# One hybrid layer: attention beside gated causal convolution, then squared-ReLU feed-forward

A Trainium2 kernel in Tile, and a series of changes to it. Each change is traced through the code, then its result is given.

Weights stream from HBM through `raw` and are split into `hi` and `lo` parts, and the tensor engine forms three products per block mostly into the two `mm` slots of `pmain`. The first convolution groups multiply unsplit fp32 words against `xg`; later groups use the split, normalised `xa`. `tick()` runs about once per weight load during tracing: it calls what `later` scheduled for that tick, then removes convolution taps from `fillers` at `rate[0]` per tick, so this work lies between matmuls. Attention output goes to blocks 0 to 7 of `ma` and the normalised convolution to blocks 8 to 15, which the output projection then consumes; the feed-forward follows. Semaphores come from tracked tile accesses, and a tile gets its slot at its first write, in traced order within a tag.

## The inputs

The reference program's inputs, by name, type and shape:

~~~text
x: float32 [1, 256, 2048]
g_mix_pre: float32 [1, 2048]
w_in: float32 [1, 2048, 5120]
b_glu: float32 [1, 2048]
w_dw: float32 [1, 31, 1024]
b_dw: float32 [1, 1024]
ln_conv_g: float32 [1, 1024]
ln_conv_b: float32 [1, 1024]
w_out: float32 [1, 2048, 2048]
g_mix_post: float32 [1, 2048]
g_ffn_pre: float32 [1, 2048]
w_ff1: float32 [1, 2048, 8192]
w_ff2: float32 [1, 8192, 2048]
g_ffn_post: float32 [1, 2048]
~~~

## The kernel

This version passes the check below.

~~~python
from collections import deque
from contextlib import ExitStack
from functools import partial
import concourse.bass as bass
import concourse.tile as tile
from concourse import mybir
from concourse.masks import make_identity
from concourse._compat import with_exitstack
F32 = mybir.dt.float32
F32R = mybir.dt.float32r
BF16 = mybir.dt.bfloat16
AF = mybir.ActivationFunctionType
ALU = mybir.AluOpType
AX = mybir.AxisListType
P = 128
S = 256
NT = S // P
D = 2048
KD = D // P
AW = 1024
NH = 8
HD = 128
CC = 1024
GC = CC // P
CW = 31
PAD = CW - 1
FF = 8192
G = 512
CH = 1024
RMS_EPS = 1e-6
LN_EPS = 1e-5
MASKED = -1e36
@with_exitstack
def tile_hybrid_layer(
    ctx: ExitStack,
    tc: tile.TileContext,
    x: bass.AP,
    xt: bass.AP,
    vecs: bass.AP,
    weights: bass.AP,
    g_mix_post: bass.AP,
    g_ffn_post: bass.AP,
    out: bass.AP,
):
    nc = tc.nc
    x2, out2 = x[0], out[0]
    const = ctx.enter_context(tc.tile_pool(name="const", bufs=1))
    wpool = ctx.enter_context(tc.tile_pool(name="wpool", bufs=1))
    apool = ctx.enter_context(tc.tile_pool(name="apool", bufs=1))
    stat = ctx.enter_context(tc.tile_pool(name="stat", bufs=2))
    pmain = ctx.enter_context(tc.tile_pool(name="pmain", bufs=2, space=bass.MemoryType.PSUM))
    paux = ctx.enter_context(tc.tile_pool(name="paux", bufs=4, space=bass.MemoryType.PSUM))
    ones = const.tile([P, P], F32, name="ones")
    nc.vector.memset(ones, 1.0)
    eps4 = const.tile([P, 1], F32, name="eps4")
    nc.vector.memset(eps4, 4.0 * RMS_EPS)
    warm = const.tile([P, 1], F32, name="warm")
    nc.scalar.activation(warm, eps4, AF.Sigmoid)
    ph2 = None
    def aux(name):
        return paux.tile([P, G], F32, tag="aux", name=name)
    for _ in range(WARM):
        nc.tensor.matmul(aux("warm")[:, :P], ones, ones, start=True, stop=True)
    def acc():
        return pmain.tile([P, 2, G], F32, tag="mm", name="mm")
    due = {}
    fillers = deque()
    rate, credit = [RATE[0]], [0]
    clock = [0]
    def later(n, fn, *args):
        due.setdefault(clock[0] + n, deque()).append((fn, args))
    def tick():
        clock[0] += 1
        for fn, args in due.pop(clock[0], ()):
            fn(*args)
        credit[0] = min(credit[0] + rate[0], len(fillers))
        while credit[0] >= 1:
            credit[0] -= 1
            fillers.popleft()()
    low_engines = [(nc.vector,)]
    chunks = [0]
    words = [0]
    def load_raw(nk, width):
        n = nk * width
        chunk, at = divmod(words[0], CH)
        words[0] += n
        raw = wpool.tile([P, CH], F32, tag="raw", name="raw", bufs=RAW_BUFS)
        tc.keep_in_program_order(nc.sync.dma_start(raw[:, :n], weights[chunk, :, at:at + n]))
        return raw[:, :n]
    def load_w(nk, width):
        n = nk * width
        def view(t):
            return t[:, :n].rearrange("p (k c) -> p k c", k=nk)
        raw = load_raw(nk, width)
        hi = wpool.tile([P, CH], F32R, tag="whi", name="whi", bufs=SPLIT_BUFS)
        lo = wpool.tile([P, CH], F32R, tag="wlo", name="wlo", bufs=SPLIT_BUFS)
        nc.scalar.activation(hi[:, :n], raw, AF.Copy)
        chunks[0] += 1
        low_engines[0][chunks[0] % len(low_engines[0])].tensor_sub(lo[:, :n], raw, hi[:, :n].bitcast(F32))
        return view(hi), view(lo)
    def mm_rows(ps, a, ak, t, wh, wl, nk, first, last, pin=False):
        tok = slice(t * P, (t + 1) * P)
        for j in range(nk):
            h, l = a[:, ak + j, 0, tok], a[:, ak + j, 1, tok]
            m = nc.tensor.matmul(ps, h, wh[:, j, :], start=first and j == 0, stop=False)
            if pin and j == 0:
                tc.keep_in_program_order(m)
            nc.tensor.matmul(ps, h, wl[:, j, :], start=False, stop=False)
            nc.tensor.matmul(ps, l, wh[:, j, :], start=False, stop=last and j == nk - 1)
    def group_rows(a, ak0, nk, stagger=0, on_first=None, during=(), on_half=None):
        ps = acc()
        pt = [ps[:, t, :] for t in range(NT)]
        if on_half:
            pt[1] = [aux("half")[:, :S] for _ in range(2)]
        elif stagger:
            pt[1] = acc()[:, 1, :]
        def second(half, ak, wh, wl, first, last):
            cs = slice(half * S, (half + 1) * S)
            mm_rows(pt[1][half], a, ak, 1, wh[:, :, cs], wl[:, :, cs], 2, first, last)
        held = []
        for k in range(0, nk, 2):
            wh, wl = load_w(2, G)
            first, last = k == 0, k == nk - 2
            mm_rows(pt[0], a, ak0 + k, 0, wh, wl, 2, first, last)
            if k >= nk - 2 * stagger:
                held.append((ak0 + k, wh, wl, first, last))
            elif on_half:
                for half in range(2):
                    second(half, ak0 + k, wh, wl, first, last)
            else:
                mm_rows(pt[1], a, ak0 + k, 1, wh, wl, 2, first, last)
            if not (last and held):
                tick()
        if held:
            on_first(pt[0])
        if on_half:
            for half in range(2):
                for args in held:
                    second(half, *args)
                on_half(half, pt[1][half])
        elif held:
            for n, (ak, wh, wl, first, last) in enumerate(held):
                mm_rows(pt[1], a, ak, 1, wh, wl, 2, first, last, pin=True)
                if n < len(during):
                    during[n]()
                tick()
        return pt[1] if stagger else ps
    def mm_cols(ps, a, ak, wh, wl, nk, first, last, tok=slice(0, S), low=True, pin=False):
        for j in range(nk):
            for b in range(2):
                o = ps[:, b, :].rearrange("p (h s) -> p h s", h=2)
                cs = slice(b * P, (b + 1) * P)
                st, en = first and j == 0, last and j == nk - 1
                def with_low():
                    if low:
                        nc.tensor.matmul(o[:, 0, :], wl[:, j, cs], a[:, ak + j, 0, :],
                                         start=False, stop=False)
                if en:
                    with_low()
                m = nc.tensor.matmul(o[:, :, tok], wh[:, j, cs], a[:, ak + j, :, tok], start=st, stop=en)
                if pin and j == 0 and b == 0:
                    tc.keep_in_program_order(m)
                if not en:
                    with_low()
    def group_cols(a):
        ps = acc()
        for c in range(KD // 4):
            mm_cols(ps, a, 4 * c, *load_w(4, 2 * P), 4, c == 0, c == KD // 4 - 1)
            tick()
        return ps
    def mm_words(ps, a, ak, nk, first, last):
        w = load_raw(nk, 2 * P).rearrange("p (k c) -> p k c", k=nk)
        for j in range(nk):
            for b in range(2):
                nc.tensor.matmul(ps[:, b, :S], w[:, j, b * P:(b + 1) * P], a[:, ak + j, :],
                                 start=first and j == 0, stop=last and j == nk - 1)
    def group_words(a):
        ps = acc()
        for c in range(KD // 4):
            mm_words(ps, a, 4 * c, 4, c == 0, c == KD // 4 - 1)
            tick()
        return ps[:, :, :S]
    def first_cols(a, during, done):
        ps, held = (acc(), acc()), []
        per = KD // 4
        for n in range(2 * per):
            g, c = divmod(n, per)
            args = (ps[g], a, 4 * c, *load_w(4, 2 * P), 4, c == 0, c == per - 1)
            if n < len(during):
                mm_cols(*args[:-1], False, tok=slice(0, P), low=False)
                during[n]()
                held.append(args)
            if n < len(during) - 1:
                continue
            for args in (held if n < len(during) else (args,)):
                if n < len(during):
                    mm_cols(*args[:-2], False, args[-1], tok=slice(P, S), pin=True)
                else:
                    mm_cols(*args)
                if args[0] is ps[0] and args[-1]:
                    done(ps[0])
                tick()
        return ps[1]
    def merged(pool, ps, z=None, scale=1.0):
        tb = pool.tile([P, 2, S], F32, tag="tb", name="tb", bufs=2)
        nc.scalar.activation(tb, ps[:, :, S:], AF.Copy, scale=scale)
        if z is None:
            z = pool.tile([P, 2, S], F32, tag="z", name="z", bufs=4 if pool is ph2 else 2)
        nc.vector.scalar_tensor_tensor(z, ps[:, :, :S], scale, tb, op0=ALU.mult, op1=ALU.add)
        return z
    def over(a, n):
        return a[:, None, :].to_broadcast([P, n, S])
    def rsqrt_row(ss, prev4, name):
        v4 = stat.tile([P, 1], F32, name=f"v4_{name}")
        nc.vector.tensor_scalar(v4, ss, -4.0 / D, prev4, op0=ALU.mult, op1=ALU.subtract)
        y = stat.tile([P, 1], F32, name=f"y_{name}")
        nc.scalar.activation(y, ss, AF.Sqrt, scale=4.0 / D, bias=prev4)
        nc.vector.reciprocal(y, y)
        t = stat.tile([P, 1], F32, name=f"t_{name}")
        nc.vector.tensor_scalar(t, v4, y, y, op0=ALU.mult, op1=ALU.mult)
        r = stat.tile([P, 1], F32, name=f"r_{name}")
        nc.vector.tensor_scalar(r, t, 3.0, y, op0=ALU.add, op1=ALU.mult)
        return r
    def sums_before(cols, n, name):
        s = stat.tile([P, 1], F32, name=f"sb_{name}")
        nc.vector.reduce_sum(s, cols[:, :n], axis=AX.X)
        p4 = stat.tile([P, 1], F32, name=f"p4_{name}")
        nc.vector.tensor_scalar(p4, s, 4.0 / D, 4.0 * RMS_EPS, op0=ALU.mult, op1=ALU.add)
        return p4
    def square_sum(dst, src):
        junk = stat.tile([P, G], BF16, name="junk", bufs=1)
        nc.scalar.activation(junk[:, :src.shape[-1]], src, AF.Square, accum_out=dst)
    def token_rows(rs, dst):
        p = aux("prow")
        for t in range(NT):
            nc.tensor.transpose(p[:, t * P:(t + 1) * P], rs[t].to_broadcast([P, P]), ident)
        nc.vector.tensor_copy(dst, p[:, :S])
    cols = const.tile([P, NVEC], F32, name="cols")
    ident = const.tile([P, P], F32, name="ident")
    make_identity(nc, ident)
    def col(name, j):
        return cols[:, VEC_AT[name] + j:VEC_AT[name] + j + 1]
    def tap_col(g, k):
        return col("taps", g * CW + k)
    last_hi = [None]
    def high(dst, kb, src, gain, tok):
        last_hi[0] = nc.scalar.activation(dst[:, kb, 0, tok], src, AF.Copy, scale=gain)
    def low(dst, kb, src, gain, tok):
        nc.vector.scalar_tensor_tensor(dst[:, kb, 1, tok], src, gain,
                                       dst[:, kb, 0, tok].bitcast(F32),
                                       op0=ALU.mult, op1=ALU.subtract)
    xa = apool.tile([P, KD, 2, S], F32R, tag="a", name="xa")
    p1 = ExitStack()
    ph1 = p1.enter_context(tc.tile_pool(name="ph1", bufs=1))
    xg = ph1.tile([P, KD, S], F32, tag="ma", name="xg")
    def x_piece(k0, nk):
        at, to = KD + k0 * S if k0 else 0, KD + (k0 + nk) * S
        tc.keep_in_program_order(nc.sync.dma_start(xraw[:, at:to], xt[:, at:to]))
        v = xraw[:, to - nk * S:to].rearrange("p (k s) -> p k s", k=nk)
        for j in range(nk):
            nc.vector.tensor_scalar_mul(xg[:, k0 + j, :], v[:, j, :], xraw[:, k0 + j:k0 + j + 1])
        sq = ph1.tile([P, 4, S], F32, tag=("v", "pT")[k0 // 4 % 2], name="xsq", bufs=2)
        nc.gpsimd.tensor_mul(sq[:, :nk, :], v, v)
        n = nk
        while n > 1:
            n //= 2
            nc.gpsimd.tensor_add(sq[:, :n, :], sq[:, :n, :], sq[:, n:2 * n, :])
        if k0:
            nc.gpsimd.tensor_add(totx, totx, sq[:, 0, :])
        else:
            nc.gpsimd.tensor_copy(totx, sq[:, 0, :])
    Rx = const.tile([P, S], F32, name="Rx")
    r_x = []
    def lnt(name):
        return ph1.tile([P, S], F32, tag="lnt", name=name, bufs=4)
    totx = lnt("totx")
    def x_columns():
        p = aux("pss")
        for t in range(NT):
            nc.tensor.matmul(p[:, t:t + 1], totx[:, t * P:(t + 1) * P], ones[:, :1], start=True, stop=True)
        for t in range(NT):
            ss = stat.tile([P, 1], F32, name="ssx")
            nc.vector.tensor_copy(ss, p[:, t:t + 1])
            r_x.append(rsqrt_row(ss, eps4, f"x{t}"))
    dist = const.tile([P, 3 * P], F32, name="dist")
    def distances():
        for n, at in ((1, 0), (2, P)):
            tc.keep_in_program_order(
                nc.gpsimd.iota(dist[:, at:at + n * P], pattern=[[1, n * P]], base=-at,
                               channel_multiplier=-1, allow_small_or_imprecise_dtypes=True))
        dmask = ph1.tile([P, 3 * P], F32, tag="sc", name="dmask", bufs=2)
        nc.gpsimd.tensor_scalar(dmask, dist, 0.0, MASKED, op0=ALU.is_gt, op1=ALU.mult)
        nc.gpsimd.tensor_add(dist, dist, dmask)
    def first_groups():
        ps = (acc(), acc())
        z = [ph1.tile([P, 2, S], F32, tag="z", name="z", bufs=2) for _ in range(2)]
        k = 0
        for nk in FIRST:
            x_piece(k, nk)
            for g in range(2):
                mm_words(ps[g], xg, k, nk, k == 0, k + nk == KD)
                tick()
                if k + nk == KD:
                    nc.scalar.activation(z[g], ps[g][:, :, :S], AF.Copy)
            k += nk
        return z
    def split(dst, kb, n, src):
        hi = dst[:, kb:kb + n, 0, :]
        nc.scalar.activation(hi, src, AF.Copy)
        nc.vector.tensor_sub(dst[:, kb:kb + n, 1, :], src, hi.bitcast(F32))
    def split_x():
        token_rows(r_x, Rx)
        for k in range(0, KD, 4):
            xn = ph1.tile([P, 4, S], F32, tag="v", name="xn", bufs=2)
            nc.vector.tensor_mul(xn, xg[:, k:k + 4, :], over(Rx, 4))
            split(xa, k, 4, xn)
    def tap_work(g):
        yp = []
        def first():
            yp.append(aux("yp").rearrange("p (b s) -> p b s", b=2))
            for b in range(2):
                nc.scalar.activation(yp[0][:, b, :], hpad[:, g + b, :S], AF.Identity,
                                     scale=tap_col(g + b, 0), bias=col("bdw", g + b))
        def tap(b, k):
            nc.vector.scalar_tensor_tensor(yp[0][:, b, :], hpad[:, g + b, k:k + S], tap_col(g + b, k),
                                           yp[0][:, b, :], op0=ALU.mult, op1=ALU.add)
        def done():
            nc.scalar.activation(y[:, g:g + 2, :], yp[0], AF.Copy)
        fillers.insert(max(0, len(fillers) - AHEAD), first)
        fillers.extend(partial(tap, b, k) for b in range(2) for k in range(1, CW))
        fillers.append(done)
    def gate_out(z, g):
        sig = ph1.tile([P, 2, S], F32, tag="sig", name="sig")
        for b in range(2):
            nc.scalar.activation(sig[:, b, :], z[:, b, :], AF.Sigmoid, bias=col("bglu", GC + g + b))
        return sig
    def value_out(z, g, sig):
        for b in range(2):
            nc.vector.scalar_tensor_tensor(hpad[:, g + b, PAD:], z[:, b, :], col("bglu", g + b),
                                           sig[:, b, :], op0=ALU.add, op1=ALU.mult)
        tap_work(g)
    def glu(zg, zv, g):
        for z in (zg, zv):
            nc.gpsimd.tensor_mul(z, z, over(Rx, 2))
        value_out(zv, g, gate_out(zg, g))
    xraw = apool.tile([P, GC * (2 * S + PAD)], F32, tag="yx", name="xraw")
    zg, zv = first_groups()
    tc.keep_in_program_order(nc.sync.dma_start(cols, vecs))
    x_columns()
    later(1, split_x)
    distances()
    yx = apool.tile([P, GC * (2 * S + PAD)], F32, tag="yx", name="yx")
    hpad = yx[:, :GC * (S + PAD)].rearrange("p (g s) -> p g s", g=GC)
    y = yx[:, GC * (S + PAD):].rearrange("p (g s) -> p g s", g=GC)
    nc.gpsimd.memset(hpad[:, :, :PAD], 0.0)
    later(2, glu, zg, zv, 0)
    ps = group_words(xg)
    z = ph1.tile([P, 2, S], F32, tag="z", name="z", bufs=2)
    nc.vector.tensor_mul(z, ps, over(Rx, 2))
    low_engines[0], rate[0] = (nc.gpsimd,), RATE[1]
    for i in range(1, 4):
        sig = gate_out(z if i == 1 else merged(ph1, group_cols(xa)), 2 * i)
        value_out(merged(ph1, group_cols(xa)), 2 * i, sig)
    low_engines[0], rate[0] = (nc.vector, nc.gpsimd), RATE[2]
    def head_cols(ps, scale, tag):
        return merged(ph1, ps, ph1.tile([P, 2, S], F32, tag=tag, name=tag), scale)
    def scores(pair, qT, kT, pT):
        sc = ph1.tile([P, 2, 3 * P], F32, tag="sc", name="sc", bufs=2)
        mx = stat.tile([P, 2, 2], F32, name="mx")
        sm = stat.tile([P, 2, 2], F32, name="sm")
        for h in range(2):
            p = aux("psc")
            nc.tensor.matmul(p[:, :P], qT[:, h, :P], kT[:, h, :P], start=True, stop=True)
            nc.tensor.matmul(p[:, P:3 * P], qT[:, h, P:], kT[:, h, :], start=True, stop=True)
            slope = 2.0 ** (-8.0 * (2 * pair + h + 1) / NH)
            nc.vector.scalar_tensor_tensor(sc[:, h, :], dist, slope, p[:, :3 * P],
                                           op0=ALU.mult, op1=ALU.add)
        nc.vector.reduce_max(mx[:, :, 0], sc[:, :, :P], axis=AX.X)
        nc.vector.reduce_max(mx[:, :, 1], sc[:, :, P:], axis=AX.X)
        nc.vector.tensor_scalar_mul(mx, mx, -1.0)
        parts = [(h, t, sc[:, h, :P] if t == 0 else sc[:, h, P:]) for h in range(2) for t in range(NT)]
        for h, t, s in parts:
            nc.scalar.activation(s, s, AF.Exp, bias=mx[:, h, t:t + 1], accum_out=sm[:, h, t:t + 1])
        nc.vector.reciprocal(sm, sm)
        for h, t, s in parts:
            nc.vector.tensor_scalar_mul(s, s, sm[:, h, t:t + 1])
        later(3, weights_t, sc, pT)
    def weights_t(sc, pT):
        for h in range(2):
            p = aux("ppt")
            for j in range(3):
                nc.tensor.transpose(p[:, j * P:(j + 1) * P], sc[:, h, j * P:(j + 1) * P], ident)
            nc.scalar.activation(pT[:, h, :], p[:, :3 * P], AF.Copy)
    def values(half, pTs, v):
        for b in range(2):
            p = aux("pav").rearrange("p (j s) -> p j s", j=2)
            for j in range(2):
                h = 2 * b + j
                hs = slice(h * HD, (h + 1) * HD)
                nc.tensor.matmul(p[:, j, :], v[:, 0, hs], pTs[b][:, j, :2 * P], start=True, stop=False)
                nc.tensor.matmul(p[:, j, P:], v[:, 1, hs], pTs[b][:, j, 2 * P:], start=False, stop=True)
            split(ma, 4 * half + 2 * b, 2, p)
    def channel_mean(src, name):
        tot = lnt(f"tot_{name}")
        nc.vector.reduce_sum(tot, src.rearrange("p g s -> p s g"), axis=AX.X)
        p = aux(f"pm_{name}")
        nc.tensor.matmul(p[:, :S], ones, tot, start=True, stop=True)
        return p[:, :S]
    ysq = hpad[:, :, :S]
    def ln_1():
        mu = lnt("mu")
        nc.vector.tensor_scalar_mul(mu, channel_mean(y, "mu"), 1.0 / CC)
        nc.vector.tensor_sub(y, y, over(mu, GC))
        nc.scalar.activation(ysq, y, AF.Square)
    def ln_2():
        var = channel_mean(ysq, "var")
        v1 = lnt("v1")
        nc.vector.tensor_scalar(v1, var, 1.0 / CC, LN_EPS, op0=ALU.mult, op1=ALU.add)
        rs = lnt("rs")
        nc.scalar.activation(rs, v1, AF.Sqrt)
        nc.vector.reciprocal(rs, rs)
        tn = lnt("tn")
        nc.vector.tensor_mul(tn, rs, rs)
        nc.vector.tensor_mul(tn, tn, v1)
        nc.vector.tensor_scalar(tn, tn, -0.5, 1.5, op0=ALU.mult, op1=ALU.add)
        nc.vector.tensor_mul(rs, rs, tn)
        nc.vector.tensor_mul(y, y, over(rs, GC))
        for g in range(GC):
            last = nc.scalar.activation(ysq[:, g, :], y[:, g, :], AF.Silu,
                                        bias=col("lnb", g), scale=col("lng", g))
        with tc.issue_after(last.ins):
            nc.scalar.activation(warm, eps4, AF.Sqrt)
        for b in range(4):
            split(ma, GC + 2 * b, 2, ysq[:, 2 * b:2 * b + 2, :])
    def ln_when_ready():
        if fillers:
            later(1, ln_when_ready)
        else:
            low_engines[0] = (nc.vector,)
            ln_1()
            later(4, ln_2)
    ma = ph1.tile([P, KD, 2, S], F32R, tag="ma", name="ma")
    for half in range(2):
        pTs = []
        for b in range(2):
            qT = head_cols(group_cols(xa), HD ** -0.5, "qT")
            kT = head_cols(group_cols(xa), 1.0, "kT")
            pT = ph1.tile([P, 2, 3 * P], F32, tag="pT", name="pT", bufs=2)
            pTs.append(pT)
            later(3, scores, 2 * half + b, qT, kT, pT)
        if half:
            later(1, ln_when_ready)
        ps = group_rows(xa, 0, KD)
        v = ph1.tile([P, NT, G], F32, tag="v", name="v", bufs=2)
        nc.scalar.activation(v, ps, AF.Copy)
        later(1, values, half, pTs, v)
    gains = [ph1.tile([P, G], F32, tag=tag, name="gains") for tag in ("qT", "kT", "sig")]
    gains.append(ph1.tile([P, G], F32, tag="z", name="gains", bufs=2))
    for n in range(4):
        nc.gpsimd.dma_start(gains[n], g_mix_post[:, n * G:(n + 1) * G].to_broadcast([P, G]))
    part = []
    for c in range(3):
        ps = group_rows(ma, 0, NH)
        pc = ph1.tile([P, NT, G], F32, tag="v" if c < 2 else "pT", name="part", bufs=2)
        nc.scalar.activation(pc, ps, AF.Copy)
        part.append(pc)
    mg = ph1.tile([P, NT, G], F32, tag="pT", name="mg", bufs=2)
    xs = apool.tile([P, NT, D], F32, tag="yx", name="xs")
    nc.gpsimd.dma_start(xs, x2.rearrange("(t p) d -> p t d", p=P))
    ssq = [stat.tile([P, 4], F32, name=f"ssq{t}") for t in range(NT)]
    for c in range(3):
        ps = group_rows(ma, NH, GC)
        pc = part[c]
        nc.vector.tensor_add(pc, ps, pc)
        for t in range(NT):
            square_sum(ssq[t][:, c:c + 1], pc[:, t, :])
            nc.gpsimd.tensor_mul(pc[:, t, :], pc[:, t, :], gains[c])
    part.append(mg)
    p4m = [None] * NT
    ha = apool.tile([P, KD, 2, S], F32R, tag="a", name="ha")
    r_f = [None] * NT
    def mix_scale(t, ps):
        square_sum(ssq[t][:, 3:4], ps)
        r = rsqrt_row(ssq[t][:, 3:4], p4m[t], f"m{t}")
        for c in range(3):
            hidden(t, r, c)
        tc.keep_in_program_order(nc.vector.tensor_mul(mg[:, t, :], ps, gains[3]))
        hidden(t, r, 3)
    def hidden(t, r, c):
        hs = xs[:, t, c * G:(c + 1) * G]
        nc.vector.scalar_tensor_tensor(hs, part[c][:, t, :], r, hs, op0=ALU.mult, op1=ALU.add)
    def hidden_t(t, c):
        tok = slice(t * P, (t + 1) * P)
        pt = aux("pt")
        blocks = [(kb, pt[:, j * P:(j + 1) * P], col("gffn", kb))
                  for j, kb in enumerate(range(4 * c, 4 * c + 4))]
        for kb, src, gain in blocks:
            nc.tensor.transpose(src, xs[:, t, kb * P:(kb + 1) * P], ident)
        for kb, src, gain in blocks:
            high(ha, kb, src, gain, tok)
        for kb, src, gain in blocks:
            low(ha, kb, src, gain, tok)
    def hidden_scale(t):
        ss = stat.tile([P, 4], F32, name="ssh")
        with tc.issue_after(last_hi[0].ins):
            for c in range(4):
                square_sum(ss[:, c:c + 1], xs[:, t, c * G:(c + 1) * G])
        tot = stat.tile([P, 1], F32, name="toth")
        nc.vector.reduce_sum(tot, ss, axis=AX.X)
        r_f[t] = rsqrt_row(tot, eps4, f"h{t}")
    def before_last():
        for t in range(NT):
            p4m[t] = sums_before(ssq[t], 3, f"m{t}")
    later(2, before_last)
    def turned(t, *cs):
        return lambda: [hidden_t(t, c) for c in cs]
    ps1 = group_rows(ma, 0, KD, stagger=HOLD, on_first=lambda ps: mix_scale(0, ps),
                     during=[turned(0, *cs) for cs in TURN_FIRST])
    with tc.high_priority():
        mix_scale(1, ps1)
    Rf = const.tile([P, S], F32, name="Rf")
    NQ = 4
    QF = FF // NQ
    KQ = QF // P
    ssf = [stat.tile([P, 5], F32, name=f"ssf{t}") for t in range(NT)]
    p4f = [None] * NT
    def relu_squared(z, ua, kb):
        t = ph2.tile([P, 2, S], F32, name="rl", bufs=2)
        nc.vector.scalar_tensor_tensor(t, z, 0.0, over(Rf, 2), op0=ALU.max, op1=ALU.mult)
        nc.scalar.activation(ua[:, kb:kb + 2, 0, :], t, AF.Square)
        nc.gpsimd.tensor_mul(t, t, t)
        nc.vector.tensor_sub(ua[:, kb:kb + 2, 1, :], t, ua[:, kb:kb + 2, 0, :].bitcast(F32))
    low_engines[0] = (nc.gpsimd,)
    clock_1 = clock[0]
    later(5, hidden_scale, 0)
    later(6, hidden_scale, 1)
    later(8, token_rows, r_f, Rf)
    ps_first = []
    def first_done(ps):
        nonlocal ph2, gbc_ffn, fp
        p1.close()
        ph2 = ctx.enter_context(tc.tile_pool(name="ph2", bufs=1))
        gbc_ffn = ph2.tile([P, D], F32, name="gbc_ffn")
        nc.gpsimd.dma_start(gbc_ffn, g_ffn_post.to_broadcast([P, D]))
        fp = ph2.tile([P, NT, D], F32, name="fp")
        ps_first.append(merged(ph2, ps))
    gbc_ffn = fp = None
    ps_b = first_cols(ha, [turned(1, *cs) for cs in TURN_SECOND], first_done)
    ps_first.append(merged(ph2, ps_b))
    low_engines[0] = (nc.vector,)
    def out_part(t, ps, at, n, i):
        fc = fp[:, t, at:at + n]
        nc.vector.tensor_add(fc, ps, fc)
        square_sum(ssf[t][:, i:i + 1], fc)
        nc.gpsimd.tensor_mul(fc, fc, gbc_ffn[:, at:at + n])
    def out_scale(t, i):
        r = rsqrt_row(ssf[t][:, i:i + 1], p4f[t], f"f{t}")
        for a, b in OUT:
            cs = slice(a, b)
            nc.vector.scalar_tensor_tensor(fp[:, t, cs], fp[:, t, cs], r, xs[:, t, cs],
                                           op0=ALU.mult, op1=ALU.add)
            nc.sync.dma_start(out2[t * P:(t + 1) * P, cs], fp[:, t, cs])
    def before_out(t, n):
        p4f[t] = sums_before(ssf[t], n, f"f{t}")
    def out_first(ps):
        out_part(0, ps, 3 * G, G, 3)
        out_scale(0, 3)
    def out_half(half, ps):
        out_part(1, ps, 3 * G + half * S, S, 3 + half)
        if half:
            out_scale(1, 4)
        else:
            before_out(1, 4)
    for q in range(NQ):
        ua = ph2.tile([P, KQ, 2, S], F32R, tag="ua", name="ua")
        for c in range(QF // (2 * P)):
            if q or c > 2:
                relu_squared(merged(ph2, group_cols(ha)), ua, 2 * c)
                continue
            z = ps_first[c] if c < 2 else merged(ph2, group_cols(ha))
            later(max(1, clock_1 + AFTER_SCALE[c] - clock[0]), relu_squared, z, ua, 2 * c)
        for c in range(4):
            end = q == NQ - 1
            fc = fp[:, :, c * G:(c + 1) * G]
            if end and c == 3:
                later(1, before_out, 0, 3)
                group_rows(ua, 0, KQ, stagger=HOLD, on_first=out_first, on_half=out_half)
                continue
            ps = group_rows(ua, 0, KQ)
            if q == 0:
                nc.scalar.activation(fc, ps, AF.Copy)
                continue
            nc.vector.tensor_add(fc, ps, fc)
            if end:
                for t in range(NT):
                    square_sum(ssf[t][:, c:c + 1], fc[:, t, :])
                    nc.gpsimd.tensor_mul(fc[:, t, :], fc[:, t, :], gbc_ffn[:, c * G:(c + 1) * G])
WARM = 6
RAW_BUFS = 4
SPLIT_BUFS = 7
FIRST = (1, 1, 2, 2, 2, 2, 2, 2, 2)
RATE = (2, 5.5, 3)
AHEAD = 8
HOLD = 6
TURN_FIRST = ((), (0,), (1,), (2,), (3,))
TURN_SECOND = ((), (), (), (0,), (1,), (2, 3))
AFTER_SCALE = (9, 10, 13)
OUT = ((0, 256), (256, 512), (512, 1024), (1024, 1536), (1536, 1792), (1792, 2048))
_VECS = (("gffn", KD), ("bglu", 2 * GC), ("bdw", GC), ("lng", GC), ("lnb", GC),
         ("taps", GC * CW))
VEC_AT = {n: sum(c for _, c in _VECS[:i]) for i, (n, _) in enumerate(_VECS)}
NVEC = sum(c for _, c in _VECS)
def _layout(i):
    import numpy as np
    def block(w, k0, nk, c0, width):
        n = CH // width
        b = w[k0 * P:(k0 + nk) * P, c0:c0 + width].reshape(nk // n, n, P, width)
        return b.transpose(0, 2, 1, 3).reshape(nk // n, P, CH)
    w_in, w_out, w_ff1, w_ff2 = (np.asarray(i[n])[0] for n in ("w_in", "w_out", "w_ff1", "w_ff2"))
    W = 2 * P
    b = []
    cs = [slice(3 * AW + s * CC, 3 * AW + s * CC + W) for s in (1, 0)]
    at, first = 0, []
    for nk in FIRST:
        for c in cs:
            rows = w_in[at * P:(at + nk) * P, c].reshape(nk, P, W)
            first.append(rows.transpose(1, 0, 2).reshape(P, nk * W))
        at += nk
    b.append(np.concatenate(first, axis=1).reshape(P, -1, CH).transpose(1, 0, 2))
    for g in range(1, 4):
        b += [block(w_in, 0, KD, 3 * AW + CC + g * W, W), block(w_in, 0, KD, 3 * AW + g * W, W)]
    for h in range(2):
        for p in range(2):
            b += [block(w_in, 0, KD, s * AW + h * G + p * W, W) for s in range(2)]
        b.append(block(w_in, 0, KD, 2 * AW + h * G, G))
    b += [block(w_out, k0, NH, c * G, G) for k0 in (0, NH) for c in range(3)]
    b.append(block(w_out, 0, KD, 3 * G, G))
    for q in range(4):
        b += [block(w_ff1, 0, KD, q * D + c * W, W) for c in range(D // W)]
        b += [block(w_ff2, q * KD, KD, c * G, G) for c in range(4)]
    def columns(v):
        return np.asarray(v).reshape(-1, P).T
    taps = np.asarray(i["w_dw"])[0].reshape(CW, GC, P).transpose(2, 1, 0).reshape(P, GC * CW)
    vecs = [columns(i[n]) for n in ("g_ffn_pre", "b_glu", "b_dw", "ln_conv_g", "ln_conv_b")]
    x = np.asarray(i["x"])
    return {
        "x": x,
        "xt": np.concatenate([columns(i["g_mix_pre"]),
                              x[0].T.reshape(KD, P, S).transpose(1, 0, 2).reshape(P, KD * S)], axis=1),
        "vecs": np.concatenate(vecs + [taps], axis=1),
        "weights": np.concatenate(b),
        "g_mix_post": np.asarray(i["g_mix_post"]),
        "g_ffn_post": np.asarray(i["g_ffn_post"]),
    }
def kernel(**inputs):
    import numpy as _np
    import concourse.bacc as _bacc
    import concourse.tile as _tile
    from concourse import mybir as _mybir
    from concourse.bass_utils import run_bass_kernel_spmd as _run
    nc = _bacc.Bacc("TRN2", target_bir_lowering=False, num_devices=1)
    arrays, args = {}, []
    for name, a in _layout(inputs).items():
        a = _np.ascontiguousarray(a)
        arrays[f"in_{name}_dram"] = a
        args.append(nc.dram_tensor(f"in_{name}_dram", a.shape, _mybir.dt.from_np(a.dtype),
                                   kind="ExternalInput").ap())
    args.append(nc.dram_tensor("out_0_dram", (1, S, D), F32, kind="ExternalOutput").ap())
    with _tile.TileContext(nc, schedule_with_timeline_sim=True) as tc:
        tile_hybrid_layer(tc, *args)
    r = _run(nc, [arrays], core_ids=[0])
    return r.results[0]["out_0_dram"]
~~~

## The check

Each version is built for the chip and then run in the instruction-level simulator with its race detector on. The run must end, and the outputs must be finite and agree with the reference within bounds. A version can fail by a data race (a PSUM bank conflict among them), a semaphore race, a deadlock, NaN or inf, wrong values, a read of memory that it has not written, or a refusal by the build. The simulator fills memory that was never written with NaN and refuses most reads of bytes that still belong to an earlier tile. Tile gives a tile its slot at its first write; tiles of one tag take their slots in the order in which the code first writes them, while other ready work may be reordered; a deadlock over slots is found when the kernel is built.

## Change 1, to the kernel above

~~~diff
--- before.py
+++ after.py
@@ -147,21 +147,20 @@
         return pt[1] if stagger else ps
     def mm_cols(ps, a, ak, wh, wl, nk, first, last, tok=slice(0, S), low=True, pin=False):
         for j in range(nk):
-            for b in range(2):
+            st, en = first and j == 0, last and j == nk - 1
+            def with_high(b):
                 o = ps[:, b, :].rearrange("p (h s) -> p h s", h=2)
-                cs = slice(b * P, (b + 1) * P)
-                st, en = first and j == 0, last and j == nk - 1
-                def with_low():
-                    if low:
-                        nc.tensor.matmul(o[:, 0, :], wl[:, j, cs], a[:, ak + j, 0, :],
-                                         start=False, stop=False)
-                if en:
-                    with_low()
-                m = nc.tensor.matmul(o[:, :, tok], wh[:, j, cs], a[:, ak + j, :, tok], start=st, stop=en)
+                m = nc.tensor.matmul(o[:, :, tok], wh[:, j, b * P:(b + 1) * P], a[:, ak + j, :, tok],
+                                     start=st, stop=en)
                 if pin and j == 0 and b == 0:
                     tc.keep_in_program_order(m)
-                if not en:
-                    with_low()
+            def with_low(b):
+                if low:
+                    nc.tensor.matmul(ps[:, b, :S], wl[:, j, b * P:(b + 1) * P], a[:, ak + j, 0, :],
+                                     start=False, stop=False)
+            for fn in ((with_low, with_high) if en else (with_high, with_low)):
+                fn(0)
+                fn(1)
     def group_cols(a):
         ps = acc()
         for c in range(KD // 4):
@@ -361,7 +360,7 @@
     for i in range(1, 4):
         sig = gate_out(z if i == 1 else merged(ph1, group_cols(xa)), 2 * i)
         value_out(merged(ph1, group_cols(xa)), 2 * i, sig)
-    low_engines[0], rate[0] = (nc.vector, nc.gpsimd), RATE[2]
+    low_engines[0], rate[0] = (nc.vector, nc.gpsimd, nc.gpsimd), RATE[2]
     def head_cols(ps, scale, tag):
         return merged(ph1, ps, ph1.tile([P, 2, S], F32, tag=tag, name=tag), scale)
     def scores(pair, qT, kT, pT):
@@ -383,7 +382,7 @@
             nc.scalar.activation(s, s, AF.Exp, bias=mx[:, h, t:t + 1], accum_out=sm[:, h, t:t + 1])
         nc.vector.reciprocal(sm, sm)
         for h, t, s in parts:
-            nc.vector.tensor_scalar_mul(s, s, sm[:, h, t:t + 1])
+            nc.scalar.activation(s, s, AF.Copy, scale=sm[:, h, t:t + 1])
         later(3, weights_t, sc, pT)
     def weights_t(sc, pT):
         for h in range(2):
@@ -599,7 +598,7 @@
 RAW_BUFS = 4
 SPLIT_BUFS = 7
 FIRST = (1, 1, 2, 2, 2, 2, 2, 2, 2)
-RATE = (2, 5.5, 3)
+RATE = (2, 5, 3)
 AHEAD = 8
 HOLD = 6
 TURN_FIRST = ((), (0,), (1,), (2,), (3,))
~~~

The change issues both `with_high` matmuls before both `with_low` in `mm_cols` (the reverse on the last step), scales the softmax weights on the scalar engine, gives gpsimd more subtractions, and lowers `RATE[1]` to 5. Two things are to be checked: whether each bank of `ps` sees its start matmul first and its stop matmul last, and whether `fillers` drains early enough for `ln_2` to fill `ma` before `group_rows` reads it.

`start=st` holds only at a group's first step and `stop=en` only at its last, never at the same step. `ps[:, b, :]` is 512 fp32, one bank. In `group_cols` the first step issues high 0, high 1, low 0, low 1; the last issues low 0, low 1, high 0, high 1. `first_cols` moves its early lows to a second pass, which changes neither end. By the Trainium skill, PSUM — Partial Sum Buffer, matmuls complete in program order and a start clears bits in its own bank only, so bank 1's start leaves bank 0's sum alone. Each bank sees its start first and its stop last.

`first_groups` leaves `clock` at 18, and each of four `tap_work` calls queues 62 fillers, 248 in all. `glu` runs at tick 20. Rate 2 removes 6 by tick 22 and rate 5 removes 100 by tick 42, leaving 142; rate 3 empties the queue at tick 90. `ln_when_ready` calls `ln_1` at 91, so `ln_2` is traced at 95. The `group_rows(ma, 0, NH)` calls fill ticks 91 to 102 and read blocks 0 to 7. Blocks 8 to 15 are read after tick 102, behind `ln_2`.

Verdict: it passes the check.

Result: the version passed the check.

## Change 2, to the kernel above

~~~diff
--- before.py
+++ after.py
@@ -353,7 +353,7 @@
     hpad = yx[:, :GC * (S + PAD)].rearrange("p (g s) -> p g s", g=GC)
     y = yx[:, GC * (S + PAD):].rearrange("p (g s) -> p g s", g=GC)
     nc.gpsimd.memset(hpad[:, :, :PAD], 0.0)
-    later(2, glu, zg, zv, 0)
+    later(4, glu, zg, zv, 0)
     ps = group_words(xg)
     z = ph1.tile([P, 2, S], F32, tag="z", name="z", bufs=2)
     nc.vector.tensor_mul(z, ps, over(Rx, 2))
@@ -361,7 +361,7 @@
     for i in range(1, 4):
         sig = gate_out(z if i == 1 else merged(ph1, group_cols(xa)), 2 * i)
         value_out(merged(ph1, group_cols(xa)), 2 * i, sig)
-    low_engines[0], rate[0] = (nc.vector, nc.gpsimd), RATE[2]
+    low_engines[0], rate[0] = (nc.vector, nc.gpsimd, nc.gpsimd), RATE[2]
     def head_cols(ps, scale, tag):
         return merged(ph1, ps, ph1.tile([P, 2, S], F32, tag=tag, name=tag), scale)
     def scores(pair, qT, kT, pT):
@@ -383,7 +383,7 @@
             nc.scalar.activation(s, s, AF.Exp, bias=mx[:, h, t:t + 1], accum_out=sm[:, h, t:t + 1])
         nc.vector.reciprocal(sm, sm)
         for h, t, s in parts:
-            nc.vector.tensor_scalar_mul(s, s, sm[:, h, t:t + 1])
+            nc.scalar.activation(s, s, AF.Copy, scale=sm[:, h, t:t + 1])
         later(3, weights_t, sc, pT)
     def weights_t(sc, pT):
         for h in range(2):
@@ -599,7 +599,7 @@
 RAW_BUFS = 4
 SPLIT_BUFS = 7
 FIRST = (1, 1, 2, 2, 2, 2, 2, 2, 2)
-RATE = (2, 5.5, 3)
+RATE = (2, 5, 3)
 AHEAD = 8
 HOLD = 6
 TURN_FIRST = ((), (0,), (1,), (2,), (3,))
~~~

The change runs `glu` two ticks later, scales the softmax weights on the scalar engine, gives gpsimd two of three `lo` subtractions, and lowers `RATE[1]` to 5. Two things are to be checked: whether `glu` is traced before the third `z` needs a slot held by `zg` or `zv`, and whether `fillers` drains early enough for `ln_2` to fill `ma` before `group_rows` reads it.

`first_groups` ticks twice for each of nine pieces, so `clock` is 18 and `later(4, glu, zg, zv, 0)` means tick 22. `group_words` ticks at 19, 20, 21 and 22, and the third `z` is created after it returns. `glu` is therefore traced inside the fourth tick, with `Rx` already written by `split_x` at tick 19. Its `sig` also precedes the one of `gate_out(z, ...)` in that one-slot tag. All readers of `zg` and `zv` thus stand before the third `z`, and both slots come free without it.

Each of four `tap_work` calls queues 62 fillers. Tick 22 removes 2 and ticks 23 to 42 remove 100 at rate 5, so 146 of 248 remain. At rate 3 the last goes at tick 91; `ln_1` runs at 92 and `ln_2` at 96. The reads of blocks 8 to 15 by `group_rows(ma, NH, GC)` start after tick 102, so `ma` is filled first. The scalar scaling reads `sm` after `reciprocal` wrote it, and the extra gpsimd subtractions touch SBUF only.

Verdict: it passes the check.

Result: the version passed the check.

## Change 3, on top of change 1

~~~diff
--- before.py
+++ after.py
@@ -352,7 +352,7 @@
     hpad = yx[:, :GC * (S + PAD)].rearrange("p (g s) -> p g s", g=GC)
     y = yx[:, GC * (S + PAD):].rearrange("p (g s) -> p g s", g=GC)
     nc.gpsimd.memset(hpad[:, :, :PAD], 0.0)
-    later(2, glu, zg, zv, 0)
+    later(4, glu, zg, zv, 0)
     ps = group_words(xg)
     z = ph1.tile([P, 2, S], F32, tag="z", name="z", bufs=2)
     nc.vector.tensor_mul(z, ps, over(Rx, 2))
@@ -382,7 +382,7 @@
             nc.scalar.activation(s, s, AF.Exp, bias=mx[:, h, t:t + 1], accum_out=sm[:, h, t:t + 1])
         nc.vector.reciprocal(sm, sm)
         for h, t, s in parts:
-            nc.scalar.activation(s, s, AF.Copy, scale=sm[:, h, t:t + 1])
+            nc.vector.tensor_scalar_mul(s, s, sm[:, h, t:t + 1])
         later(3, weights_t, sc, pT)
     def weights_t(sc, pT):
         for h in range(2):
@@ -390,6 +390,10 @@
             for j in range(3):
                 nc.tensor.transpose(p[:, j * P:(j + 1) * P], sc[:, h, j * P:(j + 1) * P], ident)
             nc.scalar.activation(pT[:, h, :], p[:, :3 * P], AF.Copy)
+    def split(dst, kb, n, src):
+        hi = dst[:, kb:kb + n, 0, :]
+        nc.scalar.activation(hi, src, AF.Copy)
+        nc.vector.tensor_sub(dst[:, kb:kb + n, 1, :], src, hi.bitcast(F32))
     def values(half, pTs, v):
         for b in range(2):
             p = aux("pav").rearrange("p (j s) -> p j s", j=2)
~~~

The change runs `glu` two ticks later, moves the softmax scaling back to the vector engine, and defines `split` a second time with the same body. Two things are to be checked: whether `glu` is traced before the third `z` needs a slot held by `zg` or `zv`, and whether `split_x` and `values` each find `split` bound, with the same effect, when they run.

`clock` is 18 after the nine pieces of `first_groups`, and `group_words` ticks four times, 19 to 22. `later(4, ...)` puts `glu` in the last of these ticks. The line `nc.vector.tensor_mul(z, ps, over(Rx, 2))` is traced after `group_words` returns. So the Sigmoid that reads `zg` and the `value_out` that reads `zv` are ahead of the third `z`, and `glu`'s `sig` is ahead of the next one in its single slot. The two `z` slots are released by work that needs nothing from the third.

The first `def split` stays in place and is executed before `split_x` runs at tick 19. The second is executed after tick 42 and rebinds the same local name, which `values` and `ln_2` look up when called. `values` runs at ticks 67 and 91 and finds the second body: the same Copy into `hi` and the same `tensor_sub`, with no captured state that differs. Fillers number 146 at tick 42 and drain at rate 3 by tick 91, so `ln_2` at 96 precedes the reads after tick 102.

Verdict: it passes the check.

Result: the version passed the check.

## Change 4, on top of change 1

~~~diff
--- before.py
+++ after.py
@@ -352,7 +352,7 @@
     hpad = yx[:, :GC * (S + PAD)].rearrange("p (g s) -> p g s", g=GC)
     y = yx[:, GC * (S + PAD):].rearrange("p (g s) -> p g s", g=GC)
     nc.gpsimd.memset(hpad[:, :, :PAD], 0.0)
-    later(2, glu, zg, zv, 0)
+    later(5, glu, zg, zv, 0)
     ps = group_words(xg)
     z = ph1.tile([P, 2, S], F32, tag="z", name="z", bufs=2)
     nc.vector.tensor_mul(z, ps, over(Rx, 2))
~~~

The change moves the `glu` call for the first convolution group from two ticks after its scheduling to five. Two things are to be checked: whether `zg` and `zv` can give up their `z` slots without waiting on work behind the third `z`, and whether the single `sig` slot can serve `gate_out` on `z` and `gate_out` inside `glu` in the order traced.

`zg` and `zv` occupy both `z` slots from `first_groups`, which ends at `clock` 18. `later(5, ...)` means tick 23, but `group_words` ends at tick 22. So `nc.vector.tensor_mul(z, ps, over(Rx, 2))` is traced first, then `gate_out(z, ...)`, and `glu` only in the first tick of the following `group_cols(xa)`. A slot is released after its tile's last reader. For `zg` that is the Sigmoid inside `glu`, which writes `glu`'s `sig`; for `zv` it is `value_out`, which reads that same `sig`.

Tag `sig` has one slot, and its tiles are first written in traced order: the one of `gate_out(z, ...)`, then `glu`'s. The first of them is written by a Sigmoid that reads the third `z`.

The circle closes. The third `z` waits for one of two `z` slots; both wait for `glu`'s `sig`; that waits behind the earlier `sig`; and the earlier `sig` waits for the third `z`. Reordering ready work cannot help, because no link is ready. `hpad` is never completed, so `xs` never receives the single `yx` slot either.

Verdict: it deadlocks.

Result: the version deadlocked.

~~~text
DeadlockException: Deadlock detected!
Tile xs_2587 (needed by I-2588, InstDMACopy from kernel.py::468) is waiting for a slot of tag 'yx' of pool 'apool' (bufs=1); all of that tag's slots are held by yx_302.
Tile z_365 (needed by I-366, InstTensorTensor from kernel.py::358) is waiting for a slot of tag 'z' (without tag= or offset=, a tile's tag is its name) of pool 'ph1' (bufs=2); all of that tag's slots are held by z_108, z_109.
Tile mm_494 (needed by I-501, InstMatmult from kernel.py::153) is waiting for a slot of tag 'mm' (without tag= or offset=, a tile's tag is its name) of pool 'pmain' (bufs=2); all of that tag's slots are held by mm_304, mm_370.
[cut]
~~~

## Change 5, on top of change 1

~~~diff
--- before.py
+++ after.py
@@ -204,7 +204,7 @@
         tb = pool.tile([P, 2, S], F32, tag="tb", name="tb", bufs=2)
         nc.scalar.activation(tb, ps[:, :, S:], AF.Copy, scale=scale)
         if z is None:
-            z = pool.tile([P, 2, S], F32, tag="z", name="z", bufs=4 if pool is ph2 else 2)
+            z = pool.tile([P, 2, S], F32, tag="z", name="z", bufs=4 if pool is ph2 else 3)
         nc.vector.scalar_tensor_tensor(z, ps[:, :, :S], scale, tb, op0=ALU.mult, op1=ALU.add)
         return z
     def over(a, n):
@@ -234,6 +234,7 @@
         for t in range(NT):
             nc.tensor.transpose(p[:, t * P:(t + 1) * P], rs[t].to_broadcast([P, P]), ident)
         nc.vector.tensor_copy(dst, p[:, :S])
+        return p[:, :S]
     cols = const.tile([P, NVEC], F32, name="cols")
     ident = const.tile([P, P], F32, name="ident")
     make_identity(nc, ident)
@@ -292,7 +293,7 @@
         nc.gpsimd.tensor_add(dist, dist, dmask)
     def first_groups():
         ps = (acc(), acc())
-        z = [ph1.tile([P, 2, S], F32, tag="z", name="z", bufs=2) for _ in range(2)]
+        z = [ph1.tile([P, 2, S], F32, tag="z", name="z", bufs=3) for _ in range(2)]
         k = 0
         for nk in FIRST:
             x_piece(k, nk)
@@ -308,11 +309,11 @@
         nc.scalar.activation(hi, src, AF.Copy)
         nc.vector.tensor_sub(dst[:, kb:kb + n, 1, :], src, hi.bitcast(F32))
     def split_x():
-        token_rows(r_x, Rx)
-        for k in range(0, KD, 4):
-            xn = ph1.tile([P, 4, S], F32, tag="v", name="xn", bufs=2)
-            nc.vector.tensor_mul(xn, xg[:, k:k + 4, :], over(Rx, 4))
-            split(xa, k, 4, xn)
+        R = token_rows(r_x, Rx)
+        for k in range(0, KD, 2):
+            xn = aux("xn").rearrange("p (k s) -> p k s", k=2)
+            nc.vector.tensor_mul(xn, xg[:, k:k + 2, :], over(R, 2))
+            split(xa, k, 2, xn)
     def tap_work(g):
         yp = []
         def first():
@@ -329,7 +330,7 @@
         fillers.extend(partial(tap, b, k) for b in range(2) for k in range(1, CW))
         fillers.append(done)
     def gate_out(z, g):
-        sig = ph1.tile([P, 2, S], F32, tag="sig", name="sig")
+        sig = aux("sig").rearrange("p (b s) -> p b s", b=2)
         for b in range(2):
             nc.scalar.activation(sig[:, b, :], z[:, b, :], AF.Sigmoid, bias=col("bglu", GC + g + b))
         return sig
@@ -352,15 +353,15 @@
     hpad = yx[:, :GC * (S + PAD)].rearrange("p (g s) -> p g s", g=GC)
     y = yx[:, GC * (S + PAD):].rearrange("p (g s) -> p g s", g=GC)
     nc.gpsimd.memset(hpad[:, :, :PAD], 0.0)
-    later(2, glu, zg, zv, 0)
+    later(GATE_AT, glu, zg, zv, 0)
     ps = group_words(xg)
-    z = ph1.tile([P, 2, S], F32, tag="z", name="z", bufs=2)
+    z = ph1.tile([P, 2, S], F32, tag="z", name="z", bufs=3)
     nc.vector.tensor_mul(z, ps, over(Rx, 2))
     low_engines[0], rate[0] = (nc.gpsimd,), RATE[1]
     for i in range(1, 4):
         sig = gate_out(z if i == 1 else merged(ph1, group_cols(xa)), 2 * i)
         value_out(merged(ph1, group_cols(xa)), 2 * i, sig)
-    low_engines[0], rate[0] = (nc.vector, nc.gpsimd, nc.gpsimd), RATE[2]
+    low_engines[0], rate[0] = (nc.vector, nc.gpsimd, nc.gpsimd, nc.gpsimd), RATE[2]
     def head_cols(ps, scale, tag):
         return merged(ph1, ps, ph1.tile([P, 2, S], F32, tag=tag, name=tag), scale)
     def scores(pair, qT, kT, pT):
@@ -401,7 +402,9 @@
             split(ma, 4 * half + 2 * b, 2, p)
     def channel_mean(src, name):
         tot = lnt(f"tot_{name}")
-        nc.vector.reduce_sum(tot, src.rearrange("p g s -> p s g"), axis=AX.X)
+        nc.vector.tensor_add(ysq[:, :4, :], src[:, :4, :], src[:, 4:, :])
+        nc.vector.tensor_add(ysq[:, :2, :], ysq[:, :2, :], ysq[:, 2:4, :])
+        nc.vector.tensor_add(tot, ysq[:, 0, :], ysq[:, 1, :])
         p = aux(f"pm_{name}")
         nc.tensor.matmul(p[:, :S], ones, tot, start=True, stop=True)
         return p[:, :S]
@@ -431,13 +434,12 @@
             nc.scalar.activation(warm, eps4, AF.Sqrt)
         for b in range(4):
             split(ma, GC + 2 * b, 2, ysq[:, 2 * b:2 * b + 2, :])
-    def ln_when_ready():
-        if fillers:
-            later(1, ln_when_ready)
-        else:
-            low_engines[0] = (nc.vector,)
-            ln_1()
-            later(4, ln_2)
+    def normalise():
+        print("normalise at", clock[0])
+        low_engines[0] = (nc.vector,)
+        later(1, ln_1)
+        later(5, ln_2)
+    fillers.append(normalise)
     ma = ph1.tile([P, KD, 2, S], F32R, tag="ma", name="ma")
     for half in range(2):
         pTs = []
@@ -447,16 +449,15 @@
             pT = ph1.tile([P, 2, 3 * P], F32, tag="pT", name="pT", bufs=2)
             pTs.append(pT)
             later(3, scores, 2 * half + b, qT, kT, pT)
-        if half:
-            later(1, ln_when_ready)
         ps = group_rows(xa, 0, KD)
         v = ph1.tile([P, NT, G], F32, tag="v", name="v", bufs=2)
         nc.scalar.activation(v, ps, AF.Copy)
         later(1, values, half, pTs, v)
-    gains = [ph1.tile([P, G], F32, tag=tag, name="gains") for tag in ("qT", "kT", "sig")]
-    gains.append(ph1.tile([P, G], F32, tag="z", name="gains", bufs=2))
+    gains = [ph1.tile([P, G], F32, tag=tag, name="gains") for tag in ("qT", "kT")]
+    gains += [ph1.tile([P, G], F32, tag="z", name="gains", bufs=3) for _ in range(2)]
     for n in range(4):
         nc.gpsimd.dma_start(gains[n], g_mix_post[:, n * G:(n + 1) * G].to_broadcast([P, G]))
+    print("w_out", clock[0]); assert not fillers
     part = []
     for c in range(3):
         ps = group_rows(ma, 0, NH)
@@ -598,7 +599,8 @@
 RAW_BUFS = 4
 SPLIT_BUFS = 7
 FIRST = (1, 1, 2, 2, 2, 2, 2, 2, 2)
-RATE = (2, 5, 3)
+RATE = (2, 5, 4)
+GATE_AT = 5
 AHEAD = 8
 HOLD = 6
 TURN_FIRST = ((), (0,), (1,), (2,), (3,))
~~~

The change gives `ph1`'s `z` three slots, puts `xn` and `sig` in `paux`, moves a `gains` tile to `z`, runs `glu` at `GATE_AT`, sums channels through `ysq`, and queues `normalise` in `fillers`. Two things are to be checked: whether three `z` slots cover all tiles live until `glu` is traced, and whether every tap has read `hpad` before `channel_mean` overwrites `ysq`.

Every `ph1` request for `z` says 3: `first_groups`, the line after `group_words`, `merged` with `ph1`, and two `gains`. `glu` falls at tick 18 + 5 = 23, one tick after `group_words` ends. Until then `zg`, `zv` and the third `z` are live, exactly three. The next `z`, from `merged` after tick 26, follows `glu`'s last reads of `zg` and `zv`. The `sig` of `gate_out(z, ...)` can be written first because its `z` has a slot, so `glu`'s `sig` follows in `aux`, where `sig` and `yp` together hold at most three of the four slots. Only scalar and vector instructions touch `sig` and `xn`, as the Trainium skill, PSUM — Partial Sum Buffer, requires by barring GpSimd.

Four `tap_work` calls queue 248 fillers; rate 5 removes 100 over ticks 23 to 42. `normalise` is then appended behind the remaining 148. At rate 4 it runs at tick 80, after all 240 taps and every `done`, and `ln_1` runs at 81. Each read of `hpad` is traced before `channel_mean` writes `ysq`, so the tracked accesses order them. `ln_2` at 85 precedes the reads of blocks 8 to 15 after tick 102.

Verdict: it passes the check.

Result: the version passed the check.

## Change 6, on top of change 5

~~~diff
--- before.py
+++ after.py
@@ -204,7 +204,7 @@
         tb = pool.tile([P, 2, S], F32, tag="tb", name="tb", bufs=2)
         nc.scalar.activation(tb, ps[:, :, S:], AF.Copy, scale=scale)
         if z is None:
-            z = pool.tile([P, 2, S], F32, tag="z", name="z", bufs=4 if pool is ph2 else 3)
+            z = pool.tile([P, 2, S], F32, tag="z", name="z", bufs=4 if pool is ph2 else 2)
         nc.vector.scalar_tensor_tensor(z, ps[:, :, :S], scale, tb, op0=ALU.mult, op1=ALU.add)
         return z
     def over(a, n):
@@ -293,7 +293,7 @@
         nc.gpsimd.tensor_add(dist, dist, dmask)
     def first_groups():
         ps = (acc(), acc())
-        z = [ph1.tile([P, 2, S], F32, tag="z", name="z", bufs=3) for _ in range(2)]
+        z = [ph1.tile([P, 2, S], F32, tag="z", name="z", bufs=2) for _ in range(2)]
         k = 0
         for nk in FIRST:
             x_piece(k, nk)
@@ -355,7 +355,7 @@
     nc.gpsimd.memset(hpad[:, :, :PAD], 0.0)
     later(GATE_AT, glu, zg, zv, 0)
     ps = group_words(xg)
-    z = ph1.tile([P, 2, S], F32, tag="z", name="z", bufs=3)
+    z = ph1.tile([P, 2, S], F32, tag="z", name="z", bufs=2)
     nc.vector.tensor_mul(z, ps, over(Rx, 2))
     low_engines[0], rate[0] = (nc.gpsimd,), RATE[1]
     for i in range(1, 4):
@@ -453,8 +453,8 @@
         v = ph1.tile([P, NT, G], F32, tag="v", name="v", bufs=2)
         nc.scalar.activation(v, ps, AF.Copy)
         later(1, values, half, pTs, v)
-    gains = [ph1.tile([P, G], F32, tag=tag, name="gains") for tag in ("qT", "kT")]
-    gains += [ph1.tile([P, G], F32, tag="z", name="gains", bufs=3) for _ in range(2)]
+    gains = [ph1.tile([P, G], F32, tag=tag, name="gains") for tag in ("qT", "kT", "sig")]
+    gains.append(ph1.tile([P, G], F32, tag="z", name="gains", bufs=2))
     for n in range(4):
         nc.gpsimd.dma_start(gains[n], g_mix_post[:, n * G:(n + 1) * G].to_broadcast([P, G]))
     print("w_out", clock[0]); assert not fillers
~~~

The change returns tag `z` in `ph1` from three slots to two and moves one `gains` tile back to tag `sig`, leaving `GATE_AT` at 5. Two things are to be checked: whether the `z` after `group_words` can get a slot while `glu`, traced later, still has to read `zg` and `zv`, and whether the two `sig` tiles in `aux` can be first written in traced order.

`zg` and `zv` are first written at the end of `first_groups`, at `clock` 17 and 18, and fill both `z` slots. `GATE_AT` is 5, so `glu` is traced at tick 23. `group_words` covers ticks 19 to 22, and then `nc.vector.tensor_mul(z, ps, over(Rx, 2))` asks for a third `z`. `zg` is released after the Sigmoid in `glu`, and `zv` after `value_out`, which also reads the `sig` that this Sigmoid writes. So the third `z` waits for `glu`'s `sig`.

Both `sig` tiles carry tag `aux`, which has four slots, and a free slot is not what is missing. Tiles of one tag are first written in traced order. `gate_out(z, ...)` is traced before the tick that runs `glu`, so its `sig` comes first, and its writer reads the third `z`.

The third `z` thus waits for `zg` or `zv`, these wait for `glu`'s `sig`, that waits its turn behind the earlier `sig`, and the earlier one waits for the third `z`. `ps` of `group_words` keeps its `mm` slot, `hpad` stays incomplete, and `xs` cannot take `yx`.

Verdict: it deadlocks.

Result: the version deadlocked.

~~~text
DeadlockException: Deadlock detected!
Tile xs_2607 (needed by I-2608, InstDMACopy from kernel.py::469) is waiting for a slot of tag 'yx' of pool 'apool' (bufs=1); all of that tag's slots are held by yx_302.
Tile z_381 (needed by I-382, InstTensorTensor from kernel.py::359) is waiting for a slot of tag 'z' (without tag= or offset=, a tile's tag is its name) of pool 'ph1' (bufs=2); all of that tag's slots are held by z_108, z_109.
Tile mm_510 (needed by I-517, InstMatmult from kernel.py::153) is waiting for a slot of tag 'mm' (without tag= or offset=, a tile's tag is its name) of pool 'pmain' (bufs=2); all of that tag's slots are held by mm_304, mm_386.
[cut]
~~~
